# A change to a kernel

A Trainium2 kernel in Tile. Each change is traced through the code before it is run; then its result is given, and at the end why.

## The inputs

From the reference program:

~~~python
D_MODEL = 2048
BATCH = 1
SEQ = 256
DEPTH = 4
N_MIXERS = 3
EPS = 1e-6
BLOCK = 128
NEG_INF = -1e30
N_BUCKETS = 32
MAX_DISTANCE = 128
N_BIAS_HEADS = 32
MEM_LEN = 256
MEM_HEADS = 4
MEM_HEAD_DIM = 256
MEM_WIDTH = MEM_HEADS * MEM_HEAD_DIM
SELF_WIDTH = D_MODEL
BRANCH_WIDTH = SELF_WIDTH + MEM_WIDTH
A_HEADS = 16
A_Q_LORA = 1536
A_KV_LORA = 512
A_NOPE = 128
A_ROPE = 64
A_V = 128
ROPE_THETA = 10000.0
A_IN = A_Q_LORA + A_KV_LORA + A_ROPE + MEM_WIDTH + BRANCH_WIDTH
B_HEADS = N_BIAS_HEADS
B_KV_HEADS = 4
B_HEAD_DIM = 64
IDX_HEADS = 16
IDX_DIM = 64
IDX_TOPK_MAX = 256
B_IN = (B_HEADS * B_HEAD_DIM + 2 * B_KV_HEADS * B_HEAD_DIM + IDX_HEADS * IDX_DIM
        + IDX_DIM + IDX_HEADS + MEM_WIDTH + BRANCH_WIDTH)
C_HEADS = N_BIAS_HEADS
C_KV_HEADS = 4
C_HEAD_DIM = 64
WINDOW = 128
C_IN = C_HEADS * C_HEAD_DIM + 2 * C_KV_HEADS * C_HEAD_DIM + MEM_WIDTH + BRANCH_WIDTH
N_A = (DEPTH + 2) // 3
N_B = (DEPTH + 1) // 3
N_C = DEPTH // 3
_drawn_inputs = setup_inputs
def setup_inputs(seed: int = 0) -> dict:
    key = jax.random.key(seed)
    ks = jax.random.split(key, 16)
    nrm = jax.random.normal
    f32 = jnp.float32
    return {
        "x": nrm(ks[0], (BATCH, SEQ, D_MODEL), f32),
        "mem": nrm(ks[1], (BATCH, MEM_LEN, D_MODEL), f32),
        "norm_in": 1.0 + 0.02 * nrm(ks[2], (DEPTH, D_MODEL), f32),
        "final_norm": 1.0 + 0.02 * nrm(ks[3], (D_MODEL,), f32),
        "mem_norm": 1.0 + 0.02 * nrm(ks[4], (D_MODEL,), f32),
        "rel_bias": 0.2 * nrm(ks[5], (N_BUCKETS, N_BIAS_HEADS), f32),
        "w_in_a": nrm(ks[6], (N_A, D_MODEL, A_IN), f32) * D_MODEL ** -0.5,
        "a_q_norm": 1.0 + 0.02 * nrm(ks[7], (N_A, A_Q_LORA), f32),
        "w_uq": nrm(ks[8], (N_A, A_Q_LORA, A_HEADS * (A_NOPE + A_ROPE)), f32) * A_Q_LORA ** -0.5,
        "a_kv_norm": 1.0 + 0.02 * nrm(ks[9], (N_A, A_KV_LORA), f32),
        "w_ukv": nrm(ks[10], (N_A, A_KV_LORA, A_HEADS * (A_NOPE + A_V)), f32) * A_KV_LORA ** -0.5,
        "w_in_b": nrm(ks[11], (N_B, D_MODEL, B_IN), f32) * D_MODEL ** -0.5,
        "w_in_c": nrm(ks[12], (N_C, D_MODEL, C_IN), f32) * D_MODEL ** -0.5,
        "c_sinks": nrm(ks[13], (N_C, C_HEADS), f32),
        "w_mem_kv": nrm(ks[14], (DEPTH, D_MODEL, 2 * MEM_WIDTH), f32) * D_MODEL ** -0.5,
        "w_out": nrm(ks[15], (DEPTH, BRANCH_WIDTH, D_MODEL), f32) * BRANCH_WIDTH ** -0.5,
    }
def setup_inputs(seed=0):
    import zlib
    import numpy as np
    out = dict(_drawn_inputs(seed))
    spreads = {}
    factors = {'norm_in': 3.601,
     'final_norm': 2.943,
     'mem_norm': 8.0,
     'a_q_norm': 8.0,
     'a_kv_norm': 8.0,
     'c_sinks': 5.247}
    for name, (base, spread) in spreads.items():
        noise = np.random.default_rng([zlib.crc32(name.encode()), seed]).standard_normal(out[name].shape)
        drawn = base * np.exp(spread * noise) if base else spread * noise
        out[name] = __import__('jax').numpy.asarray(drawn.astype(out[name].dtype))
    for name, factor in factors.items():
        out[name] = (out[name] * factor).astype(out[name].dtype)
    return out
~~~

## The kernel

This version passes the check below. Parts that the changes do not touch are left out, as marked.

~~~python
import math
from contextlib import ExitStack
import concourse.bass as bass
import concourse.tile as tile
from concourse import mybir
from concourse._compat import with_exitstack
F32 = mybir.dt.float32
F32R = mybir.dt.float32r
I32 = mybir.dt.int32
AF = mybir.ActivationFunctionType
OP = mybir.AluOpType
AX = mybir.AxisListType
P = 128
S = 256
D = 2048
EPS = 1e-6
NEG = -1e30
TAKEN = -3e38
BIG = 3e38
A_QL, A_KVL, A_ROPE, A_NOPE = 1536, 512, 64, 128
MEMW = 1024
ST = 2
N_TAB = 384
# ... lines 24 to 29 stand in the diff
    nc = tc.nc
    depth = len(kinds)
    cst = ctx.enter_context(tc.tile_pool(name="cst", bufs=1))
    wp = ctx.enter_context(tc.tile_pool(name="wp", bufs=1))
    act = ctx.enter_context(tc.tile_pool(name="act", bufs=1))
    wk = ctx.enter_context(tc.tile_pool(name="wk", bufs=1))
    ps = ctx.enter_context(tc.tile_pool(name="ps", bufs=1, space=bass.MemoryType.PSUM))
    dr = ctx.enter_context(tc.tile_pool(name="dr", bufs=1, space=bass.MemoryType.DRAM))
    def misc(name, dt=F32):
        return ps.tile([P, 512], dt, name=name, tag="mp", bufs=4)
    def tmp(name, n=512, dt=F32):
        return wk.tile([P, n], dt, name=name, tag=f"t{n}", bufs=3)
    def small(name, n, dt=F32, bufs=None):
        return wk.tile([P, n], dt, name=name, tag=f"s{n}" if bufs is None else name,
                       bufs=bufs or 6)
    def f32(ap):
        return ap.bitcast(F32)
    def copy_act(o, i, scale=1.0):
        return nc.scalar.activation(o, i, AF.Copy, scale=scale)
    def split(hi, lo, src):
        copy_act(hi, src)
        nc.vector.tensor_sub(lo, src, f32(hi))
    behind = []
    waiting = []
    def split_in_order(hi, lo, src):
        with ExitStack() as held:
            for ins in behind:
                held.enter_context(tc.issue_after(ins))
            one = copy_act(hi, src)
            two = nc.vector.tensor_sub(lo, src, f32(hi))
        behind[:] = [one.ins, two.ins]
    x = cst.tile([P, 2, D], F32, name="x")
    ident = cst.tile([P, P], F32, name="ident")
    gvec = cst.tile([P, P], F32, name="gvec")
    mT = [act.tile([P, 2, 4, S], F32R, name="mT", tag=f"big{c}") for c in range(4)]
    raw_in = {}
# ... lines 66 to 72 left out
    def scaled(q, gcol, raw, k0=0, k1=4, pin=False):
        for k in range(k0, k1):
            g = gvec[:, gcol + k:gcol + k + 1]
            one = copy_act(q[:, 0, k, :], raw[:, k, :], scale=g)
            if pin:
                tc.keep_in_program_order(one)
# ... lines 79 to 81 left out
    features_in("mem", "xT", 4, a["c_memT"], 0, 0, 1)
    ones = cst.tile([P, P], F32, name="ones")
    nc.vector.memset(ones, 1.0)
    idle = misc("idle")
# ... lines 86 to 95 left out
    def x_rows(c):
        cs = slice(c * 1024, (c + 1) * 1024)
        tc.keep_in_program_order(nc.gpsimd.dma_start(
            x[:, :, cs], a["x"].rearrange("b (t p) d -> p t (b d)", p=P)[:, :, cs]))
# ... lines 100 to 112 left out
    def bias_tables():
        oh = wk.tile([32, N_TAB], F32, name="oh", tag="t512", bufs=3)
        tc.keep_in_program_order(nc.gpsimd.dma_start(oh, a["c_onehot"]))
        rb = wk.tile([32, 32], F32, name="rb", tag="rb", bufs=1)
        tc.keep_in_program_order(nc.gpsimd.dma_start(rb, a["rel_bias"]))
        pt = misc("pt")
        nc.tensor.matmul(pt[:32, :N_TAB], rb, oh, start=True, stop=True)
        room = act.tile([P, 2, 4, S], F32, name="tb", tag="y", bufs=1)
        for v in range(2):
            mk = wk.tile([32, N_TAB], F32, name=f"mk{v}", tag="t512", bufs=3)
# ... lines 123 to 130 left out
    def rsqrt_mean(dst, ssq, n):
        m = ssq.shape[-1]
        v = small("rv", m)
        nc.vector.tensor_scalar(v, ssq, 1.0 / n, EPS, op0=OP.mult, op1=OP.add)
# ... lines 135 to 137 left out
        nc.vector.tensor_scalar(i1, i0, -1.0, float(0x5F3759DF), op0=OP.mult, op1=OP.add)
        y = i1.bitcast(F32)
        for it in range(3):
# ... lines 141 to 145 left out
            nc.vector.scalar_tensor_tensor(y2, w, 1.5, y, op0=OP.add, op1=OP.mult)
            y = y2
    def spread(dst, cols):
        pr = misc("spr")
        for t in range(2):
            dg = wk.tile([P, S], F32, name="dg", tag="e", bufs=4)[:, :P]
# ... lines 152 to 157 left out
    def stage(w, k0, m, cols, feed=None):
        n = cols[1] if len(cols) == 2 else cols[1] * cols[4]
        wr = wp.tile([P, ST * 512], F32, name="wr", tag="wr", bufs=WR)
        src = w[k0 * P:(k0 + m) * P, :].rearrange("(k p) n -> p k n", p=P)
        dst = wr[:, :m * n].rearrange("p (k n) -> p k n", k=m)
        if feed is not None:
            for k in range(m):
                feed(k0 + k, 1)
                tc.keep_in_program_order(
                    nc.sync.dma_start(dst[:, k, :], src[:, k, cols[0]:cols[0] + n]))
        elif len(cols) == 2:
            nc.sync.dma_start(dst, src[:, :, cols[0]:cols[0] + n])
        else:
            c0, r, step, off, width = cols
            for k in range(m):
                nc.sync.dma_start(dst[:, k, :].rearrange("p (r c) -> p r c", r=r),
                                  src[:, k, c0:c0 + r * step].rearrange("p (r c) -> p r c", r=r)
                                  [:, :, off:off + width])
        return wr, n
    def parts_of(wr, n, piece=None, ahead=None):
        wh = wp.tile([P, ST * 512], F32R, name="wh", tag="wh", bufs=3)
        wl = wp.tile([P, ST * 512], F32R, name="wl", tag="wl", bufs=3)
        for c in range(0, n, piece or n):
            at = slice(c, c + (piece or n))
            if ahead is not None:
                ahead(c // piece)
            split_in_order(wh[:, at], wl[:, at], wr[:, at])
        return wh, wl
    def accumulators(name):
        return ps.tile([P, 2, 512], F32, name=f"acc_{name}", tag="acc", bufs=2)
    def rows_of_two(y, w, k0, staged):
        accs = [accumulators("wo") for c in range(2)]
        for s in range(0, 4, ST):
# ... lines 191 to 193 left out
            for c in range(2):
                wr, n = staged.pop(0) if staged else stage(w, k0 + s, ST, (c * 512, 512))
                wh, wl = parts_of(wr, ST * n)
# ... lines 197 to 208 left out
    def rows_step(acc, xt, s, kts, wh, wl, n, late=None):
# ... lines 210 to 231 left out
    def first_two(nm, w, one, two, late=None):
        accs = [accumulators(name) for name, c0, n in (one, two)]
        halves = accs[1][:].rearrange("p j (v s) -> p j v s", v=2)
        def piece(which, s, m=ST):
            name, c0, n = which
            wr, n = stage(w, s, m, (c0, n))
            return parts_of(wr, m * n)
        for c in range(4):
            s = 4 * c
            a0 = piece(one, s)
            nm.place(c)
            a1 = piece(one, s + ST)
            if late is not None:
                for v in range(2):
                    tc.keep_in_program_order(copy_act(late[:, s:s + 4, v * 64:v * 64 + 64],
# ... lines 247 to 249 left out
            if two[2] == 512:
                b0, b1 = piece(two, s), piece(two, s + ST)
                rows_step(accs[1], nm.at, s, 16, *b0, 512, late)
                rows_step(accs[1], nm.at, s + ST, 16, *b1, 512, late)
            else:
                columns_step([halves[:, j] for j in range(2)], nm.at, s, 16, *piece(two, s, 2 * ST))
        return accs[0], accs[1] if two[2] == 512 else halves
    def rows_by(xt, kts, w, k0, cols, name, hooks={}, opening=None, between={}, late=None):
        acc = accumulators(name)
        n = cols[1] if len(cols) == 2 else cols[1] * cols[4]
        step = 4 if n <= 256 else ST
        for s in range(0, kts, step):
            if opening and s >= 4:
                opening(s, step)
            wr, n = stage(w, k0 + s, step, cols, opening if opening and s < 4 else None)
            if opening:
                hooks[s][0]()
            wh, wl = parts_of(wr, step * n, n if opening and s < 8 else None,
                              hooks[s][1] if opening and s < 4 else None)
            with ExitStack() as held:
                for f in between.get(s, ()):
                    ins = f()
                    if ins is not None:
                        held.enter_context(tc.issue_after(ins))
                for k in range(step):
                    q = xt[(s + k) // 4]
                    at = slice(k * n, (k + 1) * n)
                    if late is not None:
                        late_rows(acc, late, s + k, kts, wh[:, at], wl[:, at], n)
                    for t in range(0 if late is None else 1, 2):
                        xh, xl = (q[:, v, (s + k) % 4, t * P:(t + 1) * P] for v in range(2))
                        first, last = s + k == 0, s + k == kts - 1
                        nc.tensor.matmul(acc[:, t, :n], xh, wh[:, at], start=first, stop=False)
                        nc.tensor.matmul(acc[:, t, :n], xh, wl[:, at], start=False, stop=False)
                        nc.tensor.matmul(acc[:, t, :n], xl, wh[:, at], start=False, stop=last)
            for f in () if opening else hooks.get(s, ()):
                f()
        return acc
    def columns_by(xt, kts, w, k0, cols, name, hooks={}, apart=False):
        if apart:
            acc = [misc(f"acc_{name}")[:].rearrange("p (v s) -> p v s", v=2) for j in range(2)]
        else:
            whole = accumulators(name)[:].rearrange("p j (v s) -> p j v s", v=2)
            acc = [whole[:, j] for j in range(2)]
        step = 2 * ST
        for s in range(0, kts, step):
            wr, n = stage(w, k0 + s, step, cols)
            wh, wl = parts_of(wr, step * n)
# ... lines 298 to 310 left out
    def total(acc):
        z = wk.tile([P, 2, S], F32, name="z", tag="z", bufs=2)
        copy_act(z, acc[:, :, 1, :])
        nc.vector.tensor_add(z, z, acc[:, :, 0, :])
        return z
    def head_parts(dst, acc):
        z = wk.tile([P, 2, S], F32, name="zl", tag="z", bufs=2)
        if isinstance(acc, list):
            at = [(dst[:, :, j], z[:, j], acc[j]) for j in range(2)]
            for d, zj, q in at:
                one = copy_act(d[:, 0], q[:, 0, :])
            for d, zj, q in at:
                nc.vector.tensor_sub(zj, q[:, 0, :], f32(d)[:, 0])
                two = nc.vector.tensor_add(d[:, 1], zj, q[:, 1, :])
            return one.ins, two.ins
        one = copy_act(dst[:, 0], acc[:, :, 0, :])
        nc.vector.tensor_sub(z, acc[:, :, 0, :], f32(dst)[:, 0])
        two = nc.vector.tensor_add(dst[:, 1], z, acc[:, :, 1, :])
        return one.ins, two.ins
    class Norm:
# ... lines 331 to 334 left out
        def chunk(self, c):
            if self.layer == 0:
                self.room()
                scaled(self.at[-1], 64 + c * 4, raw_in["x", c, "at"], pin=True)
            else:
                T = act.tile([P, 2, 512], F32, name="xt", tag="aux", bufs=AUX)
            for t in range(2):
                src = x[:, t, c * 512:(c + 1) * 512]
                if self.layer:
                    turned(T[:, t], src, 4)
                one = square_sum(self.ss[:, t * 4 + c:t * 4 + c + 1], src)
                if self.layer == 0:
                    tc.keep_in_program_order(one)
            if self.layer:
                raw = raw_tile("xR")[:]
                fetched(raw.rearrange("p (t w) -> p t w", t=8), stored(T), 4, nc.sync.dma_start)
                self.raw.append(raw.rearrange("p (t m b) -> p t m b", m=4, b=32))
        def room(self):
            self.at.append(act.tile([P, 2, 4, S], F32R, name="xT", tag="xT", bufs=4))
        def place(self, c):
# ... lines 355 to 357 left out
            for k in range(4):
                g = gvec[:, 64 + self.layer * 16 + c * 4 + k:65 + self.layer * 16 + c * 4 + k]
                hi, lo = (self.at[c][:, v, k].rearrange("p (t b) -> p t b", b=32) for v in range(2))
                one = tc.keep_in_program_order(copy_act(hi, self.raw[c][:, :, k], scale=g))
                two = nc.vector.scalar_tensor_tensor(lo, self.raw[c][:, :, k], g, f32(hi),
                                                     op0=OP.mult, op1=OP.subtract)
            behind.extend((one.ins, two.ins))
        def finish(self):
            s2 = small("xs2", 2)
            nc.vector.tensor_reduce(s2, self.ss.rearrange("p (t c) -> p t c", t=2), AX.X, OP.add)
# ... lines 368 to 373 left out
            self.half = wk.tile([P, S], F32, name="half", tag="half", bufs=1)
# ... lines 375 to 378 left out
    mv = [[dr.tile([P, 2, 2, 512], F32R, name=f"mv{i}{p}") for p in range(2)] for i in range(depth)]
    def memory():
# ... lines 381 to 384 left out
        def rows_in(c):
            q = act.tile([P, 2, 512], F32, name="mrow", tag="pq", bufs=PQ)
            mrow.append(q)
            tc.keep_in_program_order(nc.sync.dma_start(
                q, a["mem"].rearrange("b (t p) d -> p t (b d)", p=P)[:, :, c * 512:(c + 1) * 512]))
        def squares(c):
            for t in range(2):
                square_sum(mss[:, t * 4 + c:t * 4 + c + 1], mrow[c][:, t, :])
        def scales():
            s2 = small("ms2", 2)
            nc.vector.tensor_reduce(s2, mss.rearrange("p (t c) -> p t c", t=2), AX.X, OP.add)
            rsqrt_mean(mrstd, s2, D)
            nc.vector.tensor_scalar(m16, mrstd, 0.0625, None, op0=OP.mult)
        def loaded(c, k0, k1):
            features_in("mem", "xT", 4, a["c_memT"], c, k0, k1)
        def first(s):
            c, k = s // 4, s % 4
            if s == 14:
                rows_in(0)
            if s >= 4:
                scaled(mT[c], 4 * c, raw_in["mem", c, "at"], k, k + 2)
        def early(k):
            scaled(mT[0], 0, raw_in["mem", 0, "at"], k, k + 1)
        def second(s):
            if s < 6:
                rows_in(1 + s // 2)
            if 4 <= s < 10:
                squares((s - 4) // 2)
            if s == 12:
                squares(3)
                scales()
                values(0, 0, held.pop())
        def values(i, p_, acc):
            v = [act.tile([P, 2, 512], F32R, name="mv", tag="aux", bufs=AUX) for z in range(2)]
            for t in range(2):
                sc = mrstd[:, t:t + 1]
                copy_act(v[0][:, t, :], acc[:, t], scale=sc)
                nc.vector.scalar_tensor_tensor(v[1][:, t, :], acc[:, t], sc, f32(v[0])[:, t, :],
# ... lines 423 to 451 stand in the diff
                        f()
                acc = rows_by(mT, 16, w, 0, (p_ * 512, 512), "mk",
                              {k: [lambda k=k: second(k)] for k in range(0, 14, 2)} if start else {6: [job]})
                T = act.tile([P, 2, 512], F32, name="mkT", tag="pq", bufs=PQ)
                for t in range(2):
                    rows_ = wk.tile([P, 512], F32, name="mkz", tag="z", bufs=2)
                    copy_act(rows_, acc[:, t], scale=m16[:, t:t + 1])
                    turned(T[:, t], rows_, 4)
                d = mk[i][p_]
                for b in range(4):
                    nc.gpsimd.dma_start(
                        bass.AP(tensor=d.tensor, offset=d.offset + b * P,
                                ap=[[1024, 32], [512, 2], [32 * 1024, 4], [1, P]]),
                        T[b * 32:(b + 1) * 32].rearrange("q t (j e) -> q t j e", j=4))
                if start:
                    late_constants()
                job()
        assert not jobs
    def turned(T, rows_, n):
        return nc.vector.transpose(T.rearrange("p (j m b) -> p m j b", j=n, b=32),
                            rows_.rearrange("p (m j b) -> p m j b", j=n, b=32))
    def stored(T):
        size = T.shape[2]
        d = dr.tile([2, P, size], F32, name="placed", tag=f"placed{size}", bufs=4)
        nc.gpsimd.dma_start(d.rearrange("t p w -> p t w"), T)
        return d, size
    def placed(raw, T, n):
        fetched(raw, stored(T), n, nc.gpsimd.dma_start)
    def fetched(raw, at, n, start):
        d, size = at
        w = size // n
        for j in range(4):
            start(raw[j * 32:(j + 1) * 32],
                  bass.AP(tensor=d.tensor, offset=d.offset + (j % n) * w,
                          ap=[[size, 32], [32 * size, 8], [1, w]]))
    def in_order(*args):
# ... lines 488 to 490 left out
    def raw_tile(name):
        return act.tile([P, 1024], F32, name=name, tag="pq", bufs=PQ)
    def transposed(dst, srcs, n=P, late=False):
        for i0 in range(0, len(srcs), 4):
            i1 = min(len(srcs), i0 + 4)
            tp = misc("tr", F32R)
            for i in range(i0, i1):
                nc.tensor.transpose(tp[:, (i - i0) * n:(i - i0 + 1) * n], srcs[i], identr[:n, :n])
            copy_act(dst(i0, i1), f32(tp)[:, :(i1 - i0) * n].rearrange("p (j c) -> p j c", c=n)[:, :, 64 * late:])
    def gate(nm, w, c0, hooks):
        gT = None
        for h in range(2):
            z = total(columns_by(nm.at, 16, w, 0, (c0 + h * S, S), "g", hooks[h]))
# ... lines 504 to 508 left out
            nc.vector.scalar_tensor_tensor(th, th, 1.0, z, op0=OP.add, op1=OP.mult)
        return gT
    def gate_by_rows(nm, w, c0, hooks={}, between={}):
        acc = rows_by(nm.at, 16, w, 0, (c0, 512), "gr", hooks, None, between)
        gT = act.tile([P, 8, 4, 32], F32, name="gTr", tag="gT", bufs=1)
        d = dr.tile([2, P, 512], F32, name="turned", tag="turned", bufs=4)
        for t in range(2):
            z = wk.tile([P, 512], F32, name="zg", tag="z", bufs=2)
            copy_act(z, acc[:, t], scale=nm.col("halves", t))
            th = tmp("th")
            nc.scalar.activation(th, z, AF.Tanh)
            nc.vector.scalar_tensor_tensor(th, th, 1.0, z, op0=OP.add, op1=OP.mult)
# ... lines 521 to 528 left out
    def gated(y, o, gT, j):
        yt = wk.tile([P, 512], F32, name="yt", tag="yt", bufs=1)
# ... lines 531 to 537 left out
        split(y[:, 0, j:j + 2, :], y[:, 1, j:j + 2, :], y3)
    def paired(y, o, gT, j):
        def by_rows(q):
            return q.rearrange("p n (t b) -> p t n b", b=32)
        yt = wk.tile([P, 512], F32, name="yt", tag="yt", bufs=1)[:].rearrange("p (t n b) -> p t n b", n=2, b=32)
        nc.vector.tensor_mul(yt, o.rearrange("p (t n b) -> p t n b", n=2, b=32), gT[:, :, j:j + 2, :])
        split(by_rows(y[:, 0, j:j + 2, :]), by_rows(y[:, 1, j:j + 2, :]), yt)
    def normalized(e, r, n):
        copy_act(e[:, :n], e[:, :n], scale=r)
    class Turn:
        def __init__(self, n, planes, raw=None, room=None):
# ... lines 549 to 552 left out
            if room is None:
                room = wk.tile([P, 768], F32, name="T", tag="T", bufs=3)
            self.T = room[:, :self.size].rearrange("p (m j n b) -> p m j n b", m=m, j=4, n=n)
        def add(self, s, es):
            for t, e in enumerate(es):
                at = [i for i, (k, u) in enumerate(self.planes) if u == t]
                step = at[1] - at[0] if len(at) > 1 else 1
                nc.vector.transpose(self.T[:, at[0]:at[-1] + 1:step, :, s, :], e[:, :len(at) * P].rearrange(
                    "p (m j b) -> p m j b", m=len(at), j=4))
        def send(self):
# ... lines 563 to 565 left out
            if self.raw is None:
                self.raw = wk.tile([P, 768], F32R, name="pL", tag="pL", bufs=3)
# ... lines 568 to 573 left out
        def parts(self):
            n = 512
            pH = wk.tile([P, 768], F32R, name="pH", tag="T", bufs=3)[:, :n]
            tc.keep_in_program_order(copy_act(pH, f32(self.raw)[:, :n]))
            nc.vector.tensor_sub(self.raw[:, :n], f32(self.raw)[:, :n], f32(pH))
            return pH, self.raw
    class Sums:
        def __init__(self, turns, sums, whole=False):
            self.turns, self.sums, self.whole = turns, sums, whole
        def steps(self, y, gT, hold=False):
# ... lines 584 to 586 left out
            def summed(z):
                last, finish = self.sums(z, y, gT, p_s[z])
                if hold and z == 1:
                    waiting.append(finish)
                else:
                    finish()
                return last
            return [lambda: parts(0), lambda: summed(0), lambda: parts(1), lambda: summed(1)]
    def masked_softmax(score, bias, scale=None, nsk=None):
        es = []
        mn, sm = small("mn", 2), small("sm", 2)
        for b in range(2):
            n = (b + 1) * P
            sp = score(b)
            e = u = wk.tile([P, S], F32, name="u", tag="e", bufs=4)
# ... lines 602 to 605 left out
            nc.vector.tensor_tensor_reduce(u[:, :n], sp[:, :n], bi, -1.0,
                                           nsk if nsk is not None else BIG,
                                           op0=OP.add, op1=OP.min, accum_out=mn[:, b:b + 1])
# ... lines 609 to 616 left out
            es.append(e)
# ... lines 618 to 631 left out
    def memory_loads(i, part):
        raw = act.tile([P, 1024], F32R, name="mkr", tag="pq", bufs=PQ)
        v = [act.tile([P, 2, 512], F32R, name="mvr", tag="aux", bufs=AUX) for z in range(2)]
        (nc.gpsimd.dma_start if part else in_order)(f32(raw[:]), mk[i][part])
        for h in range(2):
            if part:
                nc.gpsimd.dma_start(v[h], mv[i][part][:, h])
            else:
                in_order(f32(v[h][:]), f32(mv[i][part][:, h]))
        return raw, v
    def memory_project(nm, i, w, mq0, g0, part, steps, deferred, loaded=None, begun=None):
        qT, kT = [], []
        raw, v = loaded or memory_loads(i, part)
        def keys():
            hi = act.tile([P, 1024], F32R, name="mkh", tag="pq", bufs=PQ)
            tc.keep_in_program_order(copy_act(hi, f32(raw)))
            nc.vector.tensor_sub(raw, f32(raw), f32(hi))
            kT.extend(z.rearrange("p (t m b) -> p t m b", m=4, b=32) for z in (hi[:], raw[:]))
        for h in range(2):
            if part == 0:
                hooks = ({}, {4: [] if begun is not None else steps[:1]})[h]
            elif deferred:
# ... lines 654 to 658 left out
            acc = begun if h == 0 and begun is not None else columns_by(
                nm.at, 16, w, 0, (mq0 + part * 512 + h * 256, 256), "mq", hooks)
            q = act.tile([P, 2, 2, S], F32R, name="mqT", tag="pq", bufs=PQ)
            head_parts(q, acc)
            qT.append(q)
        if begun is not None:
            hooks = {4: steps}, {}
        elif deferred:
# ... lines 667 to 670 left out
    def memory_attend(nm, kT, v, qT):
        ws = []
        for h in range(2):
# ... lines 674 to 676 left out
            for b in range(2):
                sp = misc("msp")
# ... lines 679 to 681 left out
                for n_, (l, r_) in enumerate(seq):
# ... lines 683 to 686 left out
                e = wk.tile([P, S], F32, name="e", tag="e", bufs=4)
                nc.scalar.activation(e, sp[:, :S], AF.Exp, bias=ms[:, :1], scale=nm.col("rstd", b),
                                     accum_out=sm[:, b:b + 1])
                es.append(e)
# ... lines 691 to 694 left out
            turn.add(0, es)
            ws.append(turn.send())
        def sums(h, y, gT, p_s):
            pH, pL = p_s
            o = misc("mo")
            for j in range(2):
                c = (2 * h + j) * P
                seq = [(v[z][:, t, c:c + P], p_[:, t * S:(t + 1) * S])
                       for t in range(2) for z, p_ in ((0, pH), (0, pL), (1, pH))]
                for n_, (l, r_) in enumerate(seq):
                    one = nc.tensor.matmul(o[:, j * S:(j + 1) * S], l, r_, start=n_ == 0, stop=n_ == 5)
            return one.ins, lambda: gated(y, o, gT, 2 * h)
        return Sums([ws[:1], ws[1:]], lambda h, y, gT, p_s: sums(h, y, gT, p_s[0]))
    def rope(dst, src, t, n):
        cb = cos[:, t, None, :].to_broadcast([P, n, A_ROPE])
        q = A_ROPE // 2
        rot = wk.tile([P, 4, A_ROPE], F32, name="rot", tag="rot", bufs=1)[:, :n]
# ... lines 712 to 715 left out
    class Latent:
        def __init__(self, nm, i, j):
# ... lines 718 to 720 left out
            self.g0 = self.mq0 + MEMW
        def first(self):
# ... lines 723 to 727 left out
            def q_rows(c, acc):
                T = act.tile([P, 2, 512], F32, name="cqT", tag="pq", bufs=PQ)
                gots.append(raw_tile("cqR")[:].rearrange("p (t m b) -> p t m b", m=4, b=32))
                for t in range(2):
                    rows_ = wk.tile([P, 512], F32, name="cqz", tag="z", bufs=2)
                    copy_act(rows_, acc[:, t])
                    square_sum(ss[:, t * 3 + c:t * 3 + c + 1], rows_)
                    turned(T[:, t], rows_, 4)
                placed(gots[c].rearrange("p t m b -> p t (m b)"), T, 4)
            def kv_parts():
                for k in range(4):
                    g = gvec[:, 56 + j * 4 + k:57 + j * 4 + k]
                    hi, lo = (self.cT[3][:, v, k].rearrange("p (t b) -> p t b", b=32) for v in range(2))
                    tc.keep_in_program_order(copy_act(hi, raw[:, :, k], scale=g))
                    nc.vector.scalar_tensor_tensor(lo, raw[:, :, k], g, f32(hi), op0=OP.mult, op1=OP.subtract)
                tc.keep_in_program_order(copy_act(self.kr[:, 0], kraw))
                nc.vector.tensor_sub(self.kr[:, 1], kraw, f32(self.kr)[:, 0])
            def q_parts(c):
                for k in range(4):
                    g = gvec[:, 32 + j * 12 + 4 * c + k:33 + j * 12 + 4 * c + k]
                    hi, lo = (self.cT[c][:, v, k].rearrange("p (t b) -> p t b", b=32) for v in range(2))
                    tc.keep_in_program_order(copy_act(hi, gots[c][:, :, k], scale=g))
                    nc.vector.scalar_tensor_tensor(lo, gots[c][:, :, k], g, f32(hi), op0=OP.mult, op1=OP.subtract)
            for c, acc in enumerate(first_two(nm, w, ("cq", 0, 512), ("cq", 512, 512))):
                q_rows(c, acc)
            acc1 = rows_by(nm.at, 16, w, 0, (A_QL, 288), "kva")
            rows_ = act.tile([P, 2, 512], F32, name="ckv", tag="aux", bufs=AUX)
            for t in range(2):
                copy_act(rows_[:, t, :288], acc1[:, t, :288], scale=nm.col("rstd", t))
            acc2 = rows_by(nm.at, 16, w, 0, (A_QL + 288, 288), "kvb")
            ks = small("kss", 2, bufs=2)
            self.kr = act.tile([P, 2, S], F32R, name="kr", tag="kr", bufs=1)
            T = wk.tile([P, 2, A_ROPE], F32, name="krT", tag="krT", bufs=1)
            for t in range(2):
                copy_act(rows_[:, t, 288:], acc2[:, t, :224], scale=nm.col("rstd", t))
                square_sum(ks[:, t:t + 1], rows_[:, t, :])
                raw = wk.tile([P, S], F32, name="krw", tag="e", bufs=4)
                copy_act(raw[:, :A_ROPE], acc2[:, t, 224:288], scale=nm.col("rstd", t))
                kr = wk.tile([P, 1, A_ROPE], F32, name="krr", tag="krr", bufs=1)
                rope(kr, raw[:, None, :A_ROPE], t, 1)
                turned(T[:, t], kr[:, 0], 2)
            kraw = wk.tile([P, S], F32, name="kraw", tag="krh", bufs=1)
# ... lines 770 to 772 left out
            T = act.tile([P, 2, 512], F32, name="ckT", tag="pq", bufs=PQ)
            raw = raw_tile("ckR")[:].rearrange("p (t m b) -> p t m b", m=4, b=32)
            for t in range(2):
                copy_act(rows_[:, t, :], rows_[:, t, :], scale=kvr[:, t:t + 1])
                turned(T[:, t], rows_[:, t, :], 4)
            placed(raw.rearrange("p t m b -> p t (m b)"), T, 4)
            q_rows(2, rows_by(nm.at, 16, w, 0, (1024, 512), "cq",
# ... lines 780 to 782 left out
            nc.vector.tensor_reduce(s0, ss.rearrange("p (t c) -> p t c", t=2), AX.X, OP.add)
# ... lines 784 to 794 left out
        def project(self, g, steps):
# ... lines 796 to 801 left out
            if g % 2 == 0:
                acc = rows_by(self.cT[:3], 12, wq, 0, (g * 768, 8, 192, A_NOPE, A_ROPE), "qr", begin)
                begin = {}
                self.rotaries = []
                rows_ = act.tile([P, 2, 512], F32, name="qrz", tag="pq", bufs=PQ)
                for t in range(2):
                    copy_act(rows_[:, t], acc[:, t])
                for z in range(2):
                    T = tmp("qrT")[:].rearrange("p (t w) -> p t w", t=2)
                    for t in range(2):
                        rr = wk.tile([P, 4, A_ROPE], F32, name="qrr", tag="e", bufs=4)
                        rope(rr, rows_[:, t, z * S:(z + 1) * S].rearrange("p (h d) -> p h d", h=4), t, 4)
                        turned(T[:, t], rr.rearrange("p h d -> p (h d)"), 2)
                    self.rotaries.append(stored(T))
            raw = raw_tile("qrR")
            fetched(raw[:].rearrange("p (t w) -> p t w", t=8), self.rotaries.pop(0), 2, nc.gpsimd.dma_start)
            for half in range(2):
                acc = columns_by(self.cT[:3], 12, wq, 0, (g * 768 + half * 384, 2, 192, 0, A_NOPE), "qn",
                                 {} if half else begin)
                q = act.tile([P, 2, 2, S], F32R, name="qn", tag="pq", bufs=PQ)
                ahead = head_parts(q, acc)
                qn.append(q)
            def rotary():
                r4 = raw[:].rearrange("p (t m b) -> p m t b", m=4, b=32)
                with ExitStack() as held:
                    for ins in ahead + begun:
                        held.enter_context(tc.issue_after(ins))
                    tc.keep_in_program_order(copy_act(quads(qr), r4))
                    nc.vector.tensor_sub(quads(qr)[64:], r4[64:], quads(f32(qr))[64:])
            for half in range(2):
                acc = columns_by(self.cT[3:], 4, wkv, 0, (g * 1024 + half * 512, 2, 256, 0, A_NOPE), "kn",
                                 apart=half == 1)
                k = act.tile([P, 2, 2, S], F32R, name="kn", tag="pq", bufs=PQ)
                begun = head_parts(k, acc)
                kn.append(k)
            acc = rows_by(self.cT[3:], 4, wkv, 0, (g * 1024, 4, 256, A_NOPE, A_NOPE), "va",
                          {2: [rotary]})
            split(v[0][:, 0], v[0][:, 1], acc[:, 0])
            copy_act(v[1][:, 0], acc[:, 1])
            return (qn, qr, kn, v), lambda: gate_by_rows(self.nm, self.w, self.g0 + g * 512)
        def attend(self, qn, qr, kn, v):
            ws = []
            for h in range(4):
                def score(b):
                    sp = misc("sp")
# ... lines 847 to 855 left out
                    for n_, (l, r_) in enumerate(seq):
# ... lines 857 to 859 left out
                if h % 2 == 0:
                    ws.append(Turn(2, CAUSAL))
                ws[-1].add(h % 2, masked_softmax(score, lambda b, n, u: caus[:, S - n:], self.scale))
                if h % 2 == 1:
                    ws[-1].send()
            def sums(z, y, gT, p_s):
                o = misc("o")
                pp = [p_.rearrange("p (t n b) -> p t n b", n=2, b=32) for p_ in p_s[0]]
                for s in range(2):
                    c = (2 * z + s) * P
                    for n_, (u, p_) in enumerate(((0, 0), (0, 1), (1, 0))):
                        nc.tensor.matmul(o[:, s * S:(s + 1) * S], v[0][:, u, c:c + P], pp[p_][:, :8, s, :],
# ... lines 872 to 875 left out
            return Sums([ws[:1], ws[1:]], sums)
    class Grouped:
        def __init__(self, nm, i, sparse):
# ... lines 879 to 882 left out
            self.g0 = self.mq0 + MEMW
        def first(self):
            nm, w = self.nm, self.w
            self.late = act.tile([P, 16, P], F32R, name="xL", tag="y", bufs=1) if self.sparse else None
            acc, self.begun = first_two(nm, w, ("kv", self.kv0, 512),
# ... lines 888 to 898 left out
            for t in range(2):
                copy_act(kv[:, t].rearrange("p a s -> p (a s)"), acc[:, t], scale=nm.col("rstd", t))
                turned(T[:, t], kv[:, t, 0, :], 2)
            placed(raw[:].rearrange("p (t w) -> p t w", t=8), T, 2)
            def keys():
                r4 = raw[:].rearrange("p (t m b) -> p m t b", m=4, b=32)
                tc.keep_in_program_order(copy_act(quads(self.k[:, :, 0]), r4))
# ... lines 906 to 910 left out
        def dup(self, dst, rows_, n):
            s3 = rows_.rearrange("p (g d) -> p g d", g=n)[:, :, None, :].to_broadcast([P, n, 2, 64])
            hl = act.tile([P, 4, 2, 2, 64], F32R, name="hl", tag="pq", bufs=PQ)[:, :n]
            split(hl[:, :, 0], hl[:, :, 1], s3)
            transposed(dst, [hl[:, g, v].rearrange("p a b -> p (a b)") for g in range(n) for v in range(2)])
        def stacked(self, dst, src, sc, n, late=False):
            m = src.shape[0]
            s3 = src.rearrange("p (g d) -> p g d", g=n)
            hl = act.tile([P, 8, 2, 64], F32R, name="hl", tag="pq", bufs=PQ)[:m, :n]
            copy_act(hl[:, :, 0, :], s3, scale=sc)
# ... lines 921 to 923 left out
        def select(self):
# ... lines 925 to 932 left out
            copy_act(r2[:64], nm.col("rstd", 0)[64:])
            h0 = 0
            for n in (8, 4, 4):
                cols = n * 64 + (80 if h0 == 12 else 0)
                acc = self.begun if h0 == 0 else rows_by(
                    nm.at, 16, w, 0, (2560 + h0 * 64, cols), "iq",
                    late=self.late if h0 == 8 else None)
                for t in range(2):
                    sc = nm.col("rstd", t)
                    to = lambda i0, i1: iqT[h0 // 8][t][:, h0 % 8 + i0:h0 % 8 + i1]
                    if t == 0 and h0 < 12:
                        z = tmp("late")[:64, :n * 64]
                        copy_act(z, acc[64:, 0, :n * 64])
                        nc.vector.tensor_add(z, z, acc[:64, 0, :n * 64])
                        self.stacked(to, z, r2[:64], n)
                        continue
                    self.stacked(to, acc[:, t, :n * 64], sc, n, t == 0)
                    sl = slice(t * P, (t + 1) * P)
                    if h0 == 12:
                        ik = tmp("ik")[:, :80]
                        copy_act(ik, acc[:, t, 256:336], scale=sc)
# ... lines 954 to 958 left out
            copy_act(iw2[:64], even)
            copy_act(iw2[64:], odd)
            self.keys()
            room = act.tile([P, 4, S], F32, name="sco", tag="gT", bufs=1)
            for b in range(2):
# ... lines 964 to 966 left out
                for h in range(16 if b else 8):
                    sp = misc("isp")
# ... lines 969 to 972 left out
                    rl = wk.tile([P, S], F32, name="rl", tag="e", bufs=4)
# ... lines 974 to 977 left out
                    else:
                        nc.vector.scalar_tensor_tensor(sco[1 - cur][:, :n], rl[:, :n], c,
                                                       sco[cur][:, :n], op0=OP.mult, op1=OP.add)
                        cur = 1 - cur
                rows_ = slice(0, P) if b else slice(64, P)
                if b == 0:
                    copy_act(sco[1 - cur][64:, :n], sco[cur][:64, :n])
                    nc.vector.tensor_add(sco[cur][64:, :n], sco[cur][64:, :n], sco[1 - cur][64:, :n])
                    nc.vector.memset(self.sel[:64, 0, :n], 0.0)
                nc.vector.tensor_add(sco[1 - cur][rows_, :n], sco[cur][rows_, :n], caus[rows_, S - n:])
                cur = 1 - cur
                for it in range(8):
                    m8 = small("m8", 8)[rows_]
                    nc.vector.max(m8, sco[cur][rows_, :n])
                    nc.vector.match_replace(sco[1 - cur][rows_, :n], m8, sco[cur][rows_, :n], TAKEN)
                    cur = 1 - cur
                nc.vector.tensor_scalar(self.sel[rows_, b, :n], sco[cur][rows_, :n], -2e38, NEG,
                                        op0=OP.is_gt, op1=OP.mult)
        def project(self, g, steps):
            nm, ahead = self.nm, []
            acc = rows_by(nm.at, 16, self.w, 0, (g * 512, 512), "q", {8: steps[:1], 10: steps[1:2]})
            T = [tmp("qT")[:].rearrange("p (t w) -> p t w", t=2) for z in range(2)]
            for t in range(2):
                rows_ = wk.tile([P, 512], F32, name="qz", tag="z", bufs=2)
                begun = [copy_act(rows_, acc[:, t], scale=nm.col("eighth", t)).ins]
                for z in range(2):
                    begun.append(turned(T[z][:, t], rows_[:, z * S:(z + 1) * S], 2).ins)
                ahead.extend(begun)
# ... lines 1006 to 1011 left out
            q = [act.tile([P, 4, S], F32R, name="qS", tag="pq", bufs=PQ) for z in range(2)]
            def parts_q(z):
                r4 = raw[z][:].rearrange("p (t m b) -> p m t b", m=4, b=32)
                one = tc.keep_in_program_order(copy_act(quads(q[z]), r4))
                two = nc.vector.tensor_sub(quads(q[z])[64:], r4[64:], quads(f32(q[z]))[64:])
                if z == 0:
                    behind.extend((one.ins, two.ins))
# ... lines 1019 to 1021 left out
            pairs, sums = self.attend(g, q)
            hooks = {2: [lambda: behind.extend(ahead)],
                     14: [fetch, lambda: parts_q(0), pairs[0], lambda: parts_q(1)] + pairs[1:]}
            if g < 3:
                for s_, half in ((4, 0), (14, 1)):
                    hooks.setdefault(s_, []).append(lambda half=half: self.load_biases(g + 1, half))
            return sums, gate_by_rows(nm, self.w, self.g0 + g * 512, hooks, {14: steps[2:]})
        def load_biases(self, g, half):
# ... lines 1030 to 1034 left out
            self.biases[g].append(bm)
        def attend(self, g, q):
            ws = []
            def one(n_, h):
                def score(b):
                    sp = misc("sp")
# ... lines 1041 to 1055 left out
                if n_ % 2 == 0:
                    ws.append(Turn(2, CAUSAL, self.raw[n_ // 4] if n_ % 4 == 2 else None,
                                   None if n_ else self.first_turn))
                ws[-1].add(n_ % 2, masked_softmax(score, bias, None, nsk))
                if n_ % 2 == 1:
                    ws[-1].send()
            def sums(z, y, gT, p_s):
                o = misc("o")
                for t in range(2):
                    for u in (1, 0):
                        one = nc.tensor.matmul(o[64 * u:64 * u + 64, t * S:], self.v[:, t, g * 64:g * 64 + 64],
                                               p_s[u][:, 512 * t:512 + 256 * t], start=t == 0, stop=t == 1)
                return one.ins, lambda: paired(y, o, gT, 2 * z)
            order = (0, 2, 1, 3, 4, 6, 5, 7)
            def pair(m):
                for n_ in (2 * m, 2 * m + 1):
                    one(n_, order[n_])
            return [lambda m=m: pair(m) for m in range(4)], lambda: Sums([ws[:2], ws[2:]], sums, True)
    def last_out(w, part, y):
# ... lines 1075 to 1083 left out
        def add(c0, n, k, t, acc, weigh=True):
            cs = slice(c0, c0 + n)
            xs = x[:, t, cs]
            nc.vector.tensor_add(xs, xs, acc)
            square_sum(f5[:, t * 5 + k:t * 5 + k + 1], xs)
            if weigh:
                nc.vector.tensor_mul(xg[t][:, cs], xs, fg[:, cs])
# ... lines 1091 to 1095 left out
        def most(t, n):
            ss = small("fss", 1)
            nc.vector.tensor_reduce(ss, f5[:, t * 5:t * 5 + n], AX.X, OP.add)
            sv = small("fsv", 1)
            nc.vector.tensor_scalar(sv, ss, 1.0 / D, EPS, op0=OP.mult, op1=OP.add)
            return sv
        def plus(t, sv, n):
            v = small("fv", 1)
            tc.keep_in_program_order(nc.vector.scalar_tensor_tensor(
                v, f5[:, t * 5 + n:t * 5 + n + 1], 1.0 / D, sv, op0=OP.mult, op1=OP.add))
            return v
        def norm_out(t, v):
# ... lines 1108 to 1116 left out
            nc.vector.scalar_tensor_tensor(fr, w_, 1.5, r, op0=OP.add, op1=OP.mult)
            for e, (c0, c1) in enumerate(((0, 256), (896, 1216), (256, 896), (1216, 1792), (1792, 2048))):
# ... lines 1119 to 1134 left out
        for c in range(2, 4):
            acc = accumulators("wo0")[:, 0]
            for s in range(0, 4, ST):
                wr, n = stage(w, part * 4 + s, ST, (c * 512, 512))
                q = act.tile([P, 2, 4, S], F32R, name="wk", tag="xT", bufs=4)[:].rearrange(
                    "p v k c -> p v (k c)")
# ... lines 1141 to 1148 left out
        acc = accumulators("wo1")
        for e, (c, c0, n) in enumerate(((2, 0, 512), (3, 0, 256), (3, 256, 256))):
# ... lines 1151 to 1159 left out
    nm = Norm(0)
    memory()
    for i in range(depth):
        kind = kinds[i]
# ... lines 1164 to 1171 left out
        def w_out(part, y, last, chunks=range(4), between={}):
            accs = rows_of_two(y, a["w_out"][i], part * 4, staged) if not last and 0 in chunks else []
            for c in chunks:
                acc = accs[c] if c < len(accs) else rows_by(
                    [y], 4, a["w_out"][i], part * 4, (c * 512, 512), "wo", {}, None, between)
                xs = x[:, :, c * 512:(c + 1) * 512]
# ... lines 1178 to 1181 left out
        for part in (4, 0, 1, 2, 3, 5):
            if part >= 4:
# ... lines 1184 to 1187 left out
                sums = memory_attend(*at)
                gT = gating()
            elif kind:
                sums, gT = mixer.project(part, steps)
                sums = sums()
            else:
                at, gating = mixer.project(part, steps)
                sums = mixer.attend(*at)
# ... lines 1196 to 1253 left out
def kernel(**inputs):
# ... lines 1255 to 1261 left out
    for name, v in [(n, inputs[n]) for n in _INS] + list(_constants().items()) + list(_features_first(inputs).items()):
        v = _np.ascontiguousarray(v)
        arrays[f"in_{name}_dram"] = v
        args[name] = nc.dram_tensor(f"in_{name}_dram", v.shape, _mybir.dt.from_np(v.dtype),
                                    kind="ExternalInput").ap()
# ... lines 1267 to 1271 left out
~~~

## The check

Each version is built for the chip and then run in the instruction-level simulator with its race detector on. The run must end, and the outputs must be finite and agree with the reference within bounds. A version can fail by a data race, a semaphore race, a deadlock, NaN or inf, wrong values, a read of memory that it has not written, or a refusal by the build. The simulator fills memory that was never written with NaN and refuses most reads of bytes that still belong to an earlier tile. Tile gives a tile its slot at its first write; tiles of one tag take their slots in the order in which the code first writes them, while other ready work may be reordered; a deadlock over slots is found when the kernel is built. The race detector takes semaphore waits and drains, with what follows from them, as order. Queue order serves between TensorE's matmuls and transposes, except in the row-tile case below; on another engine it does not order a compute instruction's write after an earlier compute instruction's read, whatever the distance. It also counts as data races, when nothing orders them, two engines on one PSUM bank and 32-partition quadrant, reads included; two matmuls from different row tiles of one tiling mode into one bank and quadrant; and two Pool instructions in which different Q7 cores both read or both write the same 16 partitions, the cores being counted from each operand's start partition. A wait on an engine's compute instruction covers its earlier compute instructions. Most reads of SBUF or PSUM bytes last written under another tensor's name are refused, padding included.

## Change 1, to the kernel above

~~~diff
--- before.py
+++ after.py
@@ -24,6 +24,7 @@
 PQ, AUX, WR = 5, 4, 5
 IDLE = 9
 CAUSAL = [(0, 0), (0, 1), (1, 1)]
+BLOCKS = "SSPSPSPS"
 @with_exitstack
 def kernel_body(ctx: ExitStack, tc: tile.TileContext, a: dict, out: bass.AP,
                              kinds=(0, 1, 2, 0)):
@@ -423,29 +424,109 @@
                                                op0=OP.mult, op1=OP.subtract)
             for z in range(2):
                 nc.gpsimd.dma_start(mv[i][p_][:, z], v[z])
+        sT = []
+        def row_sums(c):
+            a_ = act.tile([P, 1024], F32, name="rowsA", tag="pq", bufs=PQ)[:].rearrange(
+                "p (g e t b) -> p g e t b", g=2, e=2, t=2)
+            z = act.tile([P, 1024], F32, name="rowsS", tag="pq", bufs=PQ)
+            nc.vector.tensor_add(a_.rearrange("p g e t b -> p (g e t b)"),
+                                 f32(mT[c])[:, 0].rearrange("p k s -> p (k s)"),
+                                 f32(mT[c])[:, 1].rearrange("p k s -> p (k s)"))
+            a11, a12, a21, a22 = (a_[:, :, e, t] for t in range(2) for e in range(2))
+            s_ = z[:].rearrange("p (n g b) -> p n g b", n=4, g=2)
+            nc.vector.tensor_add(s_[:, 0], a21, a22)
+            nc.vector.tensor_sub(s_[:, 1], s_[:, 0], a11)
+            nc.vector.tensor_sub(s_[:, 2], a11, a21)
+            nc.vector.tensor_sub(s_[:, 3], a12, s_[:, 1])
+            q = act.tile([P, 2, 1024], F32R, name="sT", tag="xT", bufs=4)
+            split(q[:, 0], q[:, 1], z)
+            sT.append(q[:].rearrange("p v (n g b) -> p v n g b", n=4, g=2))
+        def seven(i, w, c0):
+            two = [accumulators("st") for z in range(2)]
+            four = [misc("st") for z in range(4)]
+            bank = {"1": two[0][:, 0], "6": two[0][:, 1], "7": two[1][:, 0], "5": two[1][:, 1],
+                    "3": four[0], "4": four[1], "2": four[2], "p": four[3]}
+            left = {b: sum({"S": 0 if b == "p" else 3, "P": 6 if b in "234p" else 0}[k] for k in BLOCKS)
+                    for b in bank}
+            begun = set()
+            def product(b, xs, ws):
+                for u, v in ((0, 0), (0, 1), (1, 0)):
+                    left[b] -= 1
+                    nc.tensor.matmul(bank[b], xs[u], ws[v], start=b not in begun, stop=left[b] == 0)
+                    begun.add(b)
+            for g, kind in enumerate(BLOCKS):
+                wr = [stage(w, 2 * g + e, 1, (c0, 1024))[0] for e in range(2)]
+                rows_ = [[[mT[g // 2][:, v, 2 * (g % 2) + e, t * P:(t + 1) * P] for v in range(2)]
+                          for e in range(2)] for t in range(2)]
+                if kind == "P":
+                    for e in range(2):
+                        z = parts_of(wr[e], 1024)
+                        for n in range(2):
+                            for t in range(2):
+                                product(("23", "4p")[t][n], rows_[t][e],
+                                        [q[:, n * 512:(n + 1) * 512] for q in z])
+                    continue
+                sums = [[sT[g // 2][:, v, n, g % 2] for v in range(2)] for n in range(4)]
+                b11, b12, b21, b22 = (wr[e][:, n * 512:(n + 1) * 512] for e in range(2) for n in range(2))
+                one = [wk.tile([P, 768], F32R, name="wd", tag=tag, bufs=3)[:, :512] for tag in ("T", "pL")]
+                split_in_order(*one, b11)
+                d1 = act.tile([P, 1024], F32, name="w13", tag="pq", bufs=PQ)
+                d2 = act.tile([P, 1024], F32, name="w24", tag="pq", bufs=PQ)
+                nc.vector.tensor_sub(d1[:, :512], b12, b11)
+                nc.vector.tensor_sub(d2[:, :512], b22, d1[:, :512])
+                low = parts_of(wr[1], 1024)
+                nc.vector.tensor_sub(d2[:, 512:], b21, d2[:, :512])
+                nc.vector.tensor_sub(d1[:, 512:], b22, b12)
+                product("1", rows_[0][0], one)
+                product("2", rows_[0][1], [q[:, :512] for q in low])
+                product("3", sums[3], [q[:, 512:] for q in low])
+                z = parts_of(d2, 1024)
+                product("6", sums[1], [q[:, :512] for q in z])
+                product("4", rows_[1][1], [q[:, 512:] for q in z])
+                y_ = act.tile([P, 2, 1024], F32R, name="wy", tag="y", bufs=1)
+                z = [y_[:, v] for v in range(2)]
+                split_in_order(*z, d1)
+                product("5", sums[0], [q[:, :512] for q in z])
+                product("7", sums[2], [q[:, 512:] for q in z])
+            c_ = [act.tile([P, 2, 512], F32, name="u", tag="pq", bufs=PQ) for z in range(2)]
+            copy_act(c_[0][:, 0], bank["1"])
+            nc.vector.tensor_add(c_[0][:, 1], c_[0][:, 0], bank["6"])
+            nc.vector.tensor_add(c_[0][:, 0], c_[0][:, 0], bank["2"])
+            nc.vector.tensor_add(c_[1][:, 0], c_[0][:, 1], bank["5"])
+            nc.vector.tensor_add(c_[1][:, 1], c_[0][:, 1], bank["7"])
+            nc.vector.tensor_add(c_[0][:, 1], c_[1][:, 1], bank["4"])
+            nc.vector.tensor_add(c_[1][:, 1], c_[1][:, 1], bank["5"])
+            nc.vector.tensor_add(c_[1][:, 0], c_[1][:, 0], bank["3"])
+            nc.vector.tensor_add(c_[1][:, 1], c_[1][:, 1], bank["p"])
+            for p_ in range(2):
+                values(i, p_, c_[p_])
         def x_features(c):
             features_in("x", "y", 1, a["c_xT"], c, 0, 4)
             features_in("x", "y", 1, a["c_xT"], c + 1, 0, 4)
         held = []
         jobs = [[] for _ in range(15)]
         for at, job in ((0, bias_tables), (0, lambda: x_rows(0)),
-                        (1, lambda: x_rows(1)), (2, lambda: x_features(0)), (3, lambda: nm.chunk(0)),
-                        (5, lambda: nm.chunk(1)), (6, lambda: x_features(2)), (9, lambda: nm.chunk(2)),
-                        (11, lambda: nm.chunk(3)), (12, nm.finish)):
+                        (1, lambda: x_rows(1)), (0, lambda: row_sums(0)), (0, lambda: row_sums(1)),
+                        (1, lambda: row_sums(2)), (1, lambda: row_sums(3)),
+                        (11, lambda: x_features(0)), (12, lambda: nm.chunk(0)), (12, lambda: nm.chunk(1)),
+                        (13, lambda: x_features(2)), (14, lambda: nm.chunk(2)), (14, lambda: nm.chunk(3)),
+                        (14, nm.finish)):
             jobs[at].append(job)
         for n_, at in enumerate((3, 5, 7, 8, 10, 11, 12, 13)):
             jobs[at].append(lambda n_=n_: table_copies(n_ // 4, n_ % 4))
         for i in range(depth):
             w = a["w_mem_kv"][i]
+            if i:
+                seven(i, w, MEMW)
             for p_ in range(2):
                 start = i == p_ == 0
-                acc = rows_by(mT, 16, w, 0, (MEMW + p_ * 512, 512), "mv",
+                acc = None if i else rows_by(mT, 16, w, 0, (MEMW + p_ * 512, 512), "mv",
                               {s: [lambda s=s: first(s), lambda k, s=s: early(s + k)]
                                for s in range(0, 16, 2)} if start else {},
                               (lambda k, n: loaded(k // 4, k % 4, k % 4 + n) if k else None) if start else None)
                 if start:
                     held.append(acc)
-                else:
+                elif i == 0:
                     values(i, p_, acc)
                 def job():
                     for f in jobs.pop(0):
~~~

### Trace

1. Hunks in order.
 - `BLOCKS = "SSPSPSPS"`: a constant, five S and three P.
 - `row_sums(c)`: reads `mT[c]`; writes two `pq` tiles and one `xT` tile (`sT`).
 - `seven(i, w, c0)`: both `acc` slots, four `mp` banks, `wr`, `wh`, `wl`, `T`, `pL`, `pq`, `y`; ends in `values` (tag `aux`, DRAM `mv`).
 - Job table: `row_sums` at 0, 0, 1, 1; `x_features` moves to 11 and 13, `nm.chunk` to 12, 12, 14, 14, `nm.finish` to 14.
 - Loop: `if i: seven(i, w, MEMW)`; `rows_by(... "mv")` and the second `values` run only for i = 0.

2. Indices of `row_sums`. `mT[c][:, 0]` is [4, 256], with k = 2g+e and s = 128t+b. The view `(g e t b)` with 2·2·2·128 = 1024 matches it. The generator runs t outside and e inside, so a11=(t0,e0), a12=(t0,e1), a21=(t1,e0), a22=(t1,e1). Stored are S1=a21+a22, S2=S1−a11, S3=a11−a21, S4=a12−S2. Each plane is [P,2,128] and four planes fill 1024. Every operand is SBUF from partition 0, so no Vector op has inputs in different quadrants.

3. Products. For g = 0, `stage(w, 0, 1, (1024, 1024))` fills `wr` (ST·512 = 1024 columns) with w rows 0..127, columns 1024..2047; e = 1 takes rows 128..255. For g = 7 the k-tiles are 14 and 15, read through `mT[3]` at `2*(7%2)+e` = 2, 3 and `sT[3]` at `g % 2` = 1. These agree. d1 = [b12−b11 | b22−b12] = [T1 | T3]. d2 = [b22−T1 | b21−T2] = [T2 | −T4]. Banks: 1=a11·b11, 2=a12·b21, 3=S4·b22, 4=a22·(−T4), 5=S1·T1, 6=S2·T2, 7=S3·T3.

4. Is a sign wrong at the end? c_[0][1]=P1+P6=U2; c_[0][0]=P1+P2=c11; c_[1][0]=U2+P5; c_[1][1]=U2+P7=U3; c_[0][1]=U3+bank4=c21, where the reversed T4 turns the usual minus into a plus; c_[1][1]=U3+P5=c22; c_[1][0]+=P3 gives c12. Writing out c11 = a11b11+a12b21 agrees. `values(i, p_, c_[p_])` takes `acc[:, t]`, so c_[0]=(c11,c21) and c_[1]=(c12,c22), as required.

5. P blocks: `("23", "4p")[t][n]` puts (t0,n0) in 2, (t0,n1) in 3, (t1,n0) in 4, (t1,n1) in p. Each of these banks enters exactly one output (2→c11, 3→c12, 4→c21, p→c22), so plain products may be added there.

6. Flags. `left`: banks 1, 5, 6, 7 get 3·5 = 15; banks 2, 3, 4 get 15+3·6 = 33; p gets 18. Issued: an S block gives 3 to each of seven banks; a P block gives 2(e)·3 = 6 to each of four. Every count ends at zero. `start=b not in begun` is true once per bank; for p that is at g = 2. By the Trainium skill's PSUM page, a starting matmul clears bits over its own 2 KiB bank. Could two groups share one? Each group has 512 fp32, a full bank: `acc` [P,2,512] twice is four banks, `misc` four more, eight in all. No sharing.

7. PSUM slots. `seven` needs both `acc` slots and all four `mp` slots. At i = 1 the preceding `mk` accumulator is last read by `copy_act(rows_, acc[:, t], ...)`, earlier in program order. The held `mv` accumulator went through `second(12)`. Nothing inside `seven` asks for another `misc`. The following `mk` accumulator waits for the final adds, also earlier. The lines using `idle` are left out; it is allocated before all of this and `seven` does not touch it.

8. Combining reads: each `tensor_add` has one SBUF input and one PSUM input, and the ACT copy reads bank 1. Could PE still write a bank being read? Each bank's reader depends on its last matmul; other engines sit on different banks meanwhile, and Tile's bank tracking serializes any same-bank pair of two engines within a tile. `values` then reads SBUF `c_` with a [P,1] scale, which is legal.

9. `xT` has 4 slots of 8 KiB. Order: two mem raws, four `sT`, four `Norm.room` tiles. The mem raws are last read by `first(14)`, before job 0. Pops: (0,0) takes job 0, and each of the seven others takes two, making 15, so `assert not jobs` holds. Job 11 is inside (3,0), after `seven(3)`. The first `room` is in job 12, when `sT` has no reader left. `sT[2]` and `sT[3]` are written in job 1, before `seven(1)`; all of `mT` is complete after `first(14)`.

10. `y` has one slot. `tb` is written in job 0. Do later `table_copies` read it? Its body is left out, but the earlier version rewrote `y` in job 2, before the first copy in job 3, so a read at job 3 or later is unlikely: it would have held up that rewrite. `seven(1)` stands after job 2. In each S block `y_` is last read by product 7 before the next block's `y_`. `x_features(0)` is job 11, after `seven(3)`. Then chunks 0 and 1 in 12, features 2 in 13, chunks 2 and 3 and `finish` in 14: the old relative order. `x_rows` stays in 0 and 1, ahead of its readers.

11. Slot deadlock in `seven`? `pq` has five: d1 and d2 per block are written in that order, and the previous pair's last accesses precede. `wh`/`wl` have three and a block takes two; `T` and `pL` have three and take one; `wr` has five and takes two. `split_in_order` chains one, low, d2, d1; d2's inputs are Vector subs written earlier that need only `wr`. Every acquisition waits on accesses earlier in program order, so no cycle forms. `values` takes four `aux` tiles out of 4, each pair released after its DMA stores.

12. Space: each new tile fits an existing tag size: `sT` and `y_` 8 KiB, `wd` 768 elements, `pq` 4 KiB. No growth. `wd` writes and reads only `[:512]`, so padding is not read. Every new F32R operand is written as F32R by `copy_act` or `tensor_sub`, as `split` does.

13. WAR on Vector: `c_[1][:, 1]` is read for c21, then rewritten by the add of bank 5. Queue order alone would not serve; Tile records WAR edges from tile access history and emits the wait. `c_[0][:, 1]` is rewritten by an op that depends on its last reader's output.

14. Precision. Sums of up to four terms are split into hi and lo anew, so three-term products keep nearly fp32 accuracy, with modest cancellation growth. Could a top-k choice flip? Selection is in layer 1 (`kinds` 0,1,2,0), before that layer's memory part reaches x, and i = 0 keeps the plain route. The values changed belong to layers 1 to 3 and only perturb smoothly.

15. Weighing: algebra, counts, banks and ring orders all close. The riskiest new access is the single `y` slot shared by `tb`, `y_` and the x features; it closes on `(11, lambda: x_features(0))` coming after `seven(3)`, and on the earlier reuse of `tb`'s slot. What remains is the unseen use of `idle` and the size of the bounds. The forecast is a pass.

Verdict before the run: it passes the check (chance of passing: 84 in 100).

### Result

The version passed the check. It also gave the right result on a Trainium2 chip.

## Why change 1 passed

A near version deadlocked:

~~~text
DeadlockException: Deadlock detected!
Tile wr_2427 (needed by I-2428, InstDMACopy from kernel.py::170) is waiting for a slot of tag 'wr' (without tag= or offset=, a tile's tag is its name) of pool 'wp' (bufs=5); all of that tag's slots are held by wr_2343, wr_2345, wr_2389, wr_2391, wr_2425.
Tile wy_2334 (needed by I-2335, InstActivation from kernel.py::49) is waiting for a slot of tag 'y' of pool 'act' (bufs=1); all of that tag's slots are held by raw_2287.
If the tiles on a line above must be live at the same time, raise bufs= for their tag or give some of them another tag.
  line 1349, in kernel: with _tile.TileContext(nc, schedule_with_timeline_sim=True) as tc:
~~~

From that version to this one:

~~~diff
--- before.py
+++ after.py
@@ -464,6 +464,6 @@
                         for n in range(2):
                             for t in range(2):
-                                product(("23", "4p")[t][n],
-                                        rows_[t][e], [q[:, n * 512:(n + 1) * 512] for q in z])
+                                product(("23", "4p")[t][n], rows_[t][e],
+                                        [q[:, n * 512:(n + 1) * 512] for q in z])
                     continue
                 sums = [[sT[g // 2][:, v, n, g % 2] for v in range(2)] for n in range(4)]
@@ -509,6 +509,6 @@
                         (1, lambda: x_rows(1)), (0, lambda: row_sums(0)), (0, lambda: row_sums(1)),
                         (1, lambda: row_sums(2)), (1, lambda: row_sums(3)),
-                        (10, lambda: x_features(0)), (11, lambda: nm.chunk(0)), (11, lambda: nm.chunk(1)),
-                        (12, lambda: x_features(2)), (13, lambda: nm.chunk(2)), (13, lambda: nm.chunk(3)),
+                        (11, lambda: x_features(0)), (12, lambda: nm.chunk(0)), (12, lambda: nm.chunk(1)),
+                        (13, lambda: x_features(2)), (14, lambda: nm.chunk(2)), (14, lambda: nm.chunk(3)),
                         (14, nm.finish)):
             jobs[at].append(job)
~~~

The easiest place to break was tag `y`, which has one slot. `seven` writes `y_` there in every S block, and `x_features` puts its raw tile there until `nm.chunk` reads it.

`(0, 0)` pops one job and every later pass pops two, so `(2, 1)` takes jobs 9 and 10 and `(3, 0)` takes 11 and 12. `seven(3)` runs between them. The passing line `(11, lambda: x_features(0))` therefore fills the slot only after the last `y_`.

With `(10, lambda: x_features(0))` the raw tile takes the slot before `seven(3)`, while its readers, `(11, lambda: nm.chunk(0))` and `(11, lambda: nm.chunk(1))`, come after it. The message shows this: `wy_2334` waits on `y`, held by `raw_2287`.

The full `wr` ring is likely the backlog, since `split_in_order` chains later splits behind the stalled one. `room` also needs an `xT` slot held by `sT`, which the products of `seven(3)` still read; that likely closes the circle too, though the message lists no `xT` wait.

The check says that tiles of one tag are first written in the order of the code. The message shows `y_` waiting on a tile whose readers are written later. Such a wait cannot end when those readers cannot run ahead of the waiting write. Here that is likely because `nm.chunk` needs the `xT` slot and its copies are pinned with `pin=True`. The job line for `x_features(2)` and chunks 2 and 3 also moves one job later, which keeps the relative order. The remaining differing lines only rewrap the `product` call.

The trace in hindsight. Step 10 decided it, with the pop count of step 9 (1 + 7·2 = 15) placing job 11 after `seven(3)`. It named the `y` slot as the riskiest access, and the near version broke exactly there.



Recounted: 15, 33 and 18 matmuls per bank; 4 + 4 PSUM banks; and the sign of bank 4.

Step 10 inferred from the earlier order that no `table_copies` reads `tb` from the slot, and step 7 set aside the left-out uses of `idle`. The build and run settle both for slots and races. The result also settles the accuracy doubt of step 14 within the check's bounds.

To carry over. When a new user joins a tag with one slot and other users run from a job table, count the pops of each pass: each tile's last reader must come before the next tile's first write in program order, unless that reader can run ahead of the waiting write. Moving a load one job earlier can put it on the wrong side of the new user.
